# A change to a kernel

A Trainium2 kernel in Tile for eight cores. Each change is traced through the code before it is run; then its result is given, and at the end why.

## The inputs

From the reference program:

~~~python
D_MODEL = 1024
BATCH = 1
SEQ = 2048
DEPTH = 1
HEAD_DIM = 64
ATT_Q_HEADS = 6
ATT_KV_HEADS = 2
ATT_GROUP = ATT_Q_HEADS // ATT_KV_HEADS
RET_HEADS = 6
POOL_WIDTH = D_MODEL - (ATT_Q_HEADS + RET_HEADS) * HEAD_DIM
POOL_WINDOWS = (2, 4, 8, 16)
POOL_GROUPS = len(POOL_WINDOWS)
POOL_GROUP_WIDTH = POOL_WIDTH // POOL_GROUPS
WINDOW = 128
BLOCK = 128
RET_CHUNK = 128
N_BUCKETS = 32
MAX_DISTANCE = 128
D_FF = 4 * D_MODEL
RMS_EPS = 1e-6
ROPE_BASE = 10000.0
NEG_INF = -1e30
ATT_Q_W = ATT_Q_HEADS * HEAD_DIM
ATT_KV_W = ATT_KV_HEADS * HEAD_DIM
RET_W = RET_HEADS * HEAD_DIM
IN_SIZES = (ATT_Q_W, ATT_KV_W, ATT_KV_W, RET_W, RET_W, RET_W, RET_W, POOL_WIDTH)
IN_WIDTH = sum(IN_SIZES)
SPLIT_POINTS = tuple(int(v) for v in np.cumsum(IN_SIZES)[:-1])
MIX_WIDTH = ATT_Q_W + RET_W + POOL_WIDTH
kernel_name = "hybrid_swa_retention_pool_block"
_drawn_inputs = setup_float32
def setup_float32(seed: int = 0) -> dict:
    key = jax.random.key(0)
    ks = jax.random.split(key, 12)
    f32 = jnp.float32
    nrm = lambda k, s: jax.random.normal(k, s, dtype=f32)
    return {
        "x": nrm(ks[0], (BATCH, SEQ, D_MODEL)),
        "attn_norm_g": 1.0 + 0.1 * nrm(ks[1], (DEPTH, D_MODEL)),
        "w_in": nrm(ks[2], (DEPTH, D_MODEL, IN_WIDTH)) * D_MODEL ** -0.5,
        "attn_sinks": 0.5 * nrm(ks[3], (DEPTH, ATT_Q_HEADS)),
        "rel_bias": 0.5 * nrm(ks[4], (N_BUCKETS, ATT_Q_HEADS)),
        "pool_w": nrm(ks[5], (DEPTH, POOL_GROUPS, POOL_GROUP_WIDTH, POOL_GROUP_WIDTH)) * POOL_GROUP_WIDTH ** -0.5,
        "pool_scale": 1.0 + 0.1 * nrm(ks[6], (DEPTH, POOL_WIDTH)),
        "w_out": nrm(ks[7], (DEPTH, MIX_WIDTH, D_MODEL)) * MIX_WIDTH ** -0.5,
        "mlp_norm_g": 1.0 + 0.1 * nrm(ks[8], (DEPTH, D_MODEL)),
        "w_up": nrm(ks[9], (DEPTH, D_MODEL, D_FF)) * D_MODEL ** -0.5,
        "w_down": nrm(ks[10], (DEPTH, D_FF, D_MODEL)) * D_FF ** -0.5,
        "final_norm_g": 1.0 + 0.1 * nrm(ks[11], (D_MODEL,)),
    }
def setup_float32(seed=0):
    import zlib
    import numpy as np
    out = dict(_drawn_inputs(seed))
    spreads = {}
    factors = {'attn_sinks': 8.0}
    for name, (base, spread) in spreads.items():
        noise = np.random.default_rng([zlib.crc32(name.encode()), seed]).standard_normal(out[name].shape)
        drawn = base * np.exp(spread * noise) if base else spread * noise
        out[name] = __import__('jax').numpy.asarray(drawn.astype(out[name].dtype))
    for name, factor in factors.items():
        out[name] = (out[name] * factor).astype(out[name].dtype)
    return out
def setup_inputs():
    return {k: jnp.asarray(v).astype(jnp.bfloat16) for k, v in setup_float32(0).items()}
~~~

## The kernel

This version passes the check below. Parts that the changes do not touch are left out, as marked.

~~~python
from contextlib import ExitStack
import ml_dtypes
import numpy as np
import concourse.bass as bass
from concourse.kernels.custom_comms.operand import DstId, remote_transfer
from concourse.libnrt import TRN2_NUM_CORES_PER_NODE, PhysicalAddress, get_dma_mask_from_physical, logical_to_physical_core_id
from concourse import mybir
from concourse.masks import make_identity
F32 = mybir.dt.float32
BF = mybir.dt.bfloat16
AF = mybir.ActivationFunctionType
ALU = mybir.AluOpType
AX = mybir.AxisListType
ET = mybir.EngineType
EPS = 1e-6
MASK = 8e30
GROUPS = [list(range(8))]
def _gather_routes(slot):
    phys = [logical_to_physical_core_id(lg, slot, trn_type="TRN2") for lg in range(TRN2_NUM_CORES_PER_NODE)]
    routes = {}
    for lg, ph in enumerate(phys):
        dst = phys[lg - lg % 8]
        routes[ph] = (lg % 8, dst, get_dma_mask_from_physical(ph, dst))
    total = {}
    for ph, (_, dst, mask) in routes.items():
        if ph != dst:
            total[dst] = total.get(dst, 0) + bin(mask).count("1")
    return {ph: r + (total[r[1]],) for ph, r in routes.items()}
def input_shard_spec():
    return {}
def _bf(a):
    return np.ascontiguousarray(np.asarray(a, np.float32).astype(ml_dtypes.bfloat16))
def _gammas():
    return 1.0 - 2.0 ** (-5.0 - np.arange(6, dtype=np.float64))
def _rot_table():
    inv = (1.0 / (np.float32(10000.0) ** np.linspace(0.0, 1.0, 32, dtype=np.float32))).astype(np.float32)
    ang = (np.arange(2048, dtype=np.float32)[:, None] * inv[None, :]).astype(np.float32).astype(np.float64)
    t = (np.arange(2048) % 256).astype(np.float64)[:, None] + 1.0
    g = _gammas()[None, :]
    dec = np.stack([0.125 * g ** (-t), g ** t], axis=1)
    trig = np.stack([np.cos(ang), np.sin(ang)], axis=1)
    tab = dec[:, :, None, :, None] * trig[:, None, :, None, :]
    return _bf(tab.reshape(2048, 768))
def _mask_table():
    j = np.arange(128)[:, None]
    i = np.arange(128)[None, :]
    return _bf((i >= j).astype(np.float32))
# ... lines 48 to 66 left out
def _bucket_table():
    dist = np.arange(512) - 127
    n = np.maximum(dist, 0)
    large = 16 + (np.log(np.maximum(n, 1) / 16) / np.log(128 / 16) * 16).astype(np.int64)
    b = np.where(n < 16, n, np.minimum(large, 31))
    tab = np.zeros((33, 512), np.float32)
    ok = (dist >= 0) & (dist < 128)
    tab[b[ok], np.arange(512)[ok]] = -8.0
    tab[32, ~ok] = MASK
    return _bf(tab)
def kernel(tc, ins, outs):
# ... lines 78 to 85 left out
    skew_d = nc.dram_tensor("skew", [6, 512], BF)
# ... lines 87 to 90 left out
    ):
        def bank(shape, dt=F32):
            return pp.tile(shape, dt, name="bk", tag="bk")
        x_sb = keep.tile([128, 2, 1024], BF, name="x_sb")
        yT = keep.tile([128, 8, 256], BF, name="yT")
        x1 = keep.tile([128, 2, 1024], F32, name="x1")
        def wchunk(k, n):
            return keep.tile([128, k, n], BF, name="wch", tag="wch", bufs=13, padded_shape=[128, 4096 // n, n] if 4096 % n == 0 else None)
        ident = keep.tile([128, 128], BF, name="ident")
        cols = keep.tile([128, 18], F32, name="cols")
        epsc = keep.tile([128, 1], F32, name="epsc")
        r2 = keep.tile([128, 2], F32, name="r2")
        with tc.sbuf_pool(name="early", bufs=1) as ep, tc.sbuf_pool(name="tmp", bufs=2) as tp:
            xT = ep.tile([128, 8, 256], BF, name="xT")
            rows = ep.tile([18, 128], BF, name="rows")
            maskt = ep.tile([128, 128], BF, name="maskt")
            tri = maskt[:]
            cot = ep.tile([128, 50], F32, name="cot")
            rot = ep.tile([128, 2, 2, 2, 192], BF, name="rot")
            brev = ep.tile([128, 6, 3, 128], BF, name="brev")
            sink = ep.tile([128, 6], BF, name="sink")
            nsink = ep.tile([128, 6], F32, name="nsink")
            pw = ep.tile([128, 2, 128], BF, name="pw")
            buck = ep.tile([33, 512], BF, name="buck")
            relb = ep.tile([33, 6], BF, name="relb")
            rvec = ep.tile([6, 512], BF, name="rvec")
            def load_in(eng, lo, hi, parts=1, between=()):
                tl = wchunk(8, hi - lo)
                kn = 8 // parts
                for c in range(parts):
                    if c:
                        between[c - 1]()
                    (eng if c == 0 else sy).dma_start(out=tl[:, c * kn:(c + 1) * kn, :], in_=w_in[0, c * kn * 128:(c + 1) * kn * 128, lo:hi].rearrange("(k p) n -> p k n", p=128))
                return tl
            def cols_of(tiles):
                def w(kt, a, b):
                    for lo, tl in tiles:
                        n = tl.shape[2]
                        if lo <= a and b <= lo + n:
                            return tl[:, kt, a - lo:b - lo]
                    raise AssertionError((a, b))
                return w
            zero = ep.tile([128, 512], BF, name="zero")
# ... lines 134 to 138 left out
            def load_x():
                pid = sy.partition_id()
                tok0 = pid * 256
                regs.extend((pid, tok0))
                for b, lo, hi in ((0, 0, 512), (0, 512, 1024), (1, 0, 1024)):
                    sy.dma_start(out=x_sb[:, b, lo:hi], in_=x[0, bass.ds(tok0 + b * 128, 128), lo:hi])
            def load_small():
                s.dma_start(out=buck[:], in_=buck_d[:, :])
                s.dma_start(out=rows[0:8, :], in_=ins["attn_norm_g"][0, :].rearrange("(k p) -> k p", p=128))
                s.preload_act_table_set("natural_log_exp_and_others")
                load_x()
            w0l = load_in(s, 0, 256, 2, (load_small,))
            pid, tok0 = regs
            w0 = cols_of([(0, w0l), (256, load_in(sy, 256, 512, 2, (lambda: None,)))])
            v.memset(epsc[:], EPS)
            prev = (v.partition_id() + 7) % 8
            g.dma_start(out=rows[8:16, :], in_=ins["mlp_norm_g"][0, :].rearrange("(k p) -> k p", p=128))
# ... lines 156 to 158 left out
            def warm_up(n, w=512):
                for i in range(n):
                    pe.matmul(warm[:, 0:w], lhsT=zero[:, 0:128], rhs=zero[:, 0:w], start=True, stop=True)
# ... lines 162 to 165 left out
            sy.dma_start(out=skew_d[:, :], in_=rvec[:])
            w2k = load_in(sy, 1024, 1408, 2, (lambda: None,))
            sy.dma_start(out=cot[:], in_=core_d[bass.ds(pid * 128, 128), :])
            sy.dma_start(out=brev[:, :, 0:2, :].rearrange("p h a n -> p h (a n)"), in_=bass.AP(skew_d, 0, [[1, 128], [512, 6], [1, 256]]))
# ... lines 170 to 175 left out
            def load_out(c):
                if c:
                    wot.append(wchunk(4, 1024))
                sy.dma_start(out=wot[c][:], in_=w_out[0, c * 512:(c + 1) * 512, :].rearrange("(k p) n -> p k n", p=128))
            def load_up(c):
                sy.dma_start(out=wut[c][:], in_=w_up[0, :, c * 512:(c + 1) * 512].rearrange("(k p) n -> p k n", p=128))
            def load_down(c):
                wdt.append(wchunk(4, 1024))
                sy.dma_start(out=wdt[c][:], in_=w_down[0, c * 512:(c + 1) * 512, :].rearrange("(k p) n -> p k n", p=128))
            pc = bank([128, 18], BF)
            pe.transpose(pc[:, 0:8], rows[0:8, :], ident[0:8, 0:8])
            v.tensor_copy(out=cols[:, 0:8], in_=pc[:, 0:8])
            def x_tile(b):
                return x_sb[:, b - 1, :]
            ssq = ep.tile([128, 3], F32, name="ssq")
            rinv = ep.tile([128, 3], F32, name="rinv")
            nrinv = ep.tile([128, 3], F32, name="nrinv")
            lnt = ep.tile([128, 3], F32, name="lnt")
            rhl = ep.tile([128, 3, 2], BF, name="rhl")
            junk = tp.tile([128, 1024], BF, name="junk", tag="junk", bufs=1)
            def row_scale(lo, hi):
                s.activation(out=lnt[:, lo:hi], in_=ssq[:, lo:hi], func=AF.Ln, scale=1.0 / 1024, bias=epsc[:])
                s.activation(out=rinv[:, lo:hi], in_=lnt[:, lo:hi], func=AF.Exp, scale=-0.5)
            pts = {}
            def x_T(b, lo, hi):
                if (b, lo) not in pts:
                    pts[b, lo] = bank([128, hi - lo, 128], BF)
                for kt in range(lo, hi):
                    pe.transpose(pts[b, lo][:, kt - lo, :], x_tile(b)[:, kt * 128:(kt + 1) * 128], ident[:])
            def x_T_out(b, lo, hi, eng, base=None):
                p0 = lo if base is None else base
                pt = pts[b, p0]
                if eng is v:
                    v.tensor_tensor(out=xT[:, lo:hi, (b - 1) * 128:b * 128], in0=pt[:, lo - p0:hi - p0, :],
                                    in1=cols[:, lo:hi].unsqueeze(2).to_broadcast([128, hi - lo, 128]), op=ALU.mult)
                else:
                    for kt in range(lo, hi):
                        s.activation(out=xT[:, kt, (b - 1) * 128:b * 128], in_=pt[:, kt - p0, :], func=AF.Copy, scale=cols[:, kt:kt + 1])
            x_T(1, 0, 4)
            x_T(1, 4, 8)
# ... lines 216 to 219 left out
            x_T_out(1, 0, 2, v)
            x_T_out(1, 2, 4, v, 0)
            x_T_out(1, 4, 8, v)
            x_T_out(2, 0, 4, v)
            x_T_out(2, 6, 8, v)
            s.activation(out=junk[:], in_=x_tile(1), func=AF.Square, accum_out=ssq[:, 1:2])
            x_T_out(2, 4, 6, s)
            s.activation(out=junk[:], in_=x_tile(2), func=AF.Square, accum_out=ssq[:, 2:3])
            row_scale(1, 3)
            wdiag = ep.tile([128, 8, 128], BF, name="wdiag")
            Rb = ep.tile([128, 3, 128], BF, name="Rb")
            g.memset(pw[:], 0.0)
            for t in range(2):
                for hh in range(2):
                    g.dma_start(out=pw[hh * 64:hh * 64 + 64, t, hh * 64:hh * 64 + 64], in_=ins["pool_w"][0, 2 * t + hh, :, :])
            mine = ep.tile([128, 480], BF, name="mine")
            S_all = ep.tile([128, 8, 480], BF, name="S_all")
            halo = ep.tile([128, 288], BF, name="halo")
            coll = ExitStack()
            cc = coll.enter_context(tc.collective(replica_groups=GROUPS, shared_outs=[S_all[:]], sems=1))
            g.dma_start(out=maskt[:], in_=mask_d[:, :])
            g.tensor_tensor(out=wdiag[:], in0=ident[:].unsqueeze(1).to_broadcast([128, 8, 128]),
                            in1=cot[:, 6:14].unsqueeze(2).to_broadcast([128, 8, 128]), op=ALU.mult)
            rb = ep.tile([128, 384], F32, name="rb")
            kN = ep.tile([128, 384], BF, name="kN")
            kX = ep.tile([128, 384], BF, name="kX")
            qT = ep.tile([128, 3, 256], BF, name="qT")
            pq = [bank([128, 2, 256]), bank([128, 256])]
            def wmm(dst, w, lo, t0, t1=384, kts=range(8), first=True, last=True):
                for kt in kts:
                    pe.matmul(dst, lhsT=w(kt, lo, lo + 128), rhs=xT[:, kt, t0 - 128:t1 - 128], start=(first and kt == 0), stop=(last and kt == 7))
            prb = bank([128, 384])
            pka = bank([128, 384])
            pk = [bank([128, 384]), None]
            def rb_split(lo, hi):
                v.tensor_copy(out=rhl[:, lo:hi, 0], in_=rinv[:, lo:hi])
                v.tensor_tensor(out=rhl[:, lo:hi, 1], in0=rinv[:, lo:hi], in1=rhl[:, lo:hi, 0], op=ALU.subtract)
            def rb_mm(b):
                for i in range(2):
                    pe.matmul(prb[:, b * 128:(b + 1) * 128], lhsT=rhl[:, b, i:i + 1].to_broadcast([128, 128]), rhs=ident[:], start=(i == 0), stop=(i == 1))
            def tokmm(ps, b, w, lo, hi, kts=range(8)):
                for kt in kts:
                    pe.matmul(ps, lhsT=xT[:, kt, (b - 1) * 128:b * 128], rhs=w(kt, lo, hi), start=(kt == 0), stop=(kt == 7))
# ... lines 263 to 272 left out
            wmm(pka[:, 128:384], w0, 384, 128)
            v.scalar_tensor_tensor(out=qT[:, 0:2, :], in0=pq[0][:], scalar=-1.0, in1=rb[:, 128:384].unsqueeze(1).to_broadcast([128, 2, 256]), op0=ALU.mult, op1=ALU.mult)
            v.tensor_tensor(out=kN[:, 128:384], in0=pka[:, 128:384], in1=rb[:, 128:384], op=ALU.mult)
            v.scalar_tensor_tensor(out=qT[:, 2, :], in0=pq[1][:], scalar=-1.0, in1=rb[:, 128:384], op0=ALU.mult, op1=ALU.mult)
            tokmm(pk[0][:], 1, w2, 0, 384)
            sc = {}
            def score(h, b):
                p, hh = h // 2, h % 2
                gi = hh if h < 4 else h - 2
                if (gi, b) not in sc:
                    sc[gi, b] = bank([128, 2, 256])
                lo = hh * 64
                kk = kN if h // 3 == hh else kX
                pe.matmul(sc[gi, b][:, p % 2, :], lhsT=qT[lo:lo + 64, p, b * 128:(b + 1) * 128],
                          rhs=kk[lo:lo + 64, b * 128:b * 128 + 256], start=True, stop=True)
            negm = ep.tile([128, 2, 6], F32, name="negm")
            den = ep.tile([128, 2, 6], F32, name="den")
            esk = ep.tile([128, 2, 6], F32, name="esk")
            prob = [[ep.tile([128, 2, 256], BF, name=f"prob{b}{i}") for i in range(3)] for b in range(2)]
            def softmax(h, b):
                p, hh = h // 2, h % 2
                src = sc[hh if h < 4 else h - 2, b][:, p % 2, :]
                ns = tp.tile([128, 256], F32, name="nscore", tag="nscore", bufs=6)
                two = lambda t_: t_.rearrange("p (a n) -> p a n", a=2)
                v.tensor_tensor_reduce(out=two(ns[:]), in0=two(src), in1=brev[:, h, 1::-1, ::-1] if b else brev[:, h, 2::-2, ::-1],
                                       scale=0.125, scalar=nsink[:, h:h + 1], op0=ALU.add, op1=ALU.min, accum_out=negm[:, b, h:h + 1])
                dst = prob[b][hh][:, p, :] if h < 4 else prob[b][2][:, hh, :]
                s.activation(out=dst, in_=ns[:], func=AF.Exp, scale=-1.0, bias=negm[:, b, h:h + 1], accum_out=den[:, b, h:h + 1])
            def softmax_norm(b):
                v.tensor_tensor(out=esk[:, b, :], in0=negm[:, b, :], in1=nsink[:], op=ALU.subtract)
                s.activation(out=esk[:, b, :], in_=esk[:, b, :], func=AF.Exp)
                v.tensor_tensor(out=den[:, b, :], in0=den[:, b, :], in1=esk[:, b, :], op=ALU.add)
                v.reciprocal(out=den[:, b, :], in_=den[:, b, :])
            v.tensor_scalar(out=nsink[:], in0=sink[:], scalar1=-1.0, scalar2=None, op0=ALU.mult)
            for kv in range(2):
                s.copy(out=kX[64 - kv * 64:128 - kv * 64, 128:384], in_=kN[kv * 64:kv * 64 + 64, 128:384])
            g.tensor_scalar(out=nrinv[:, 1:3], in0=rinv[:, 1:3], scalar1=-1.0, scalar2=None, op0=ALU.mult)
            order = (2, 3, 0, 1, 5, 4)
            for h in order:
                score(h, 1)
            pk[1] = bank([128, 384])
            tokmm(pk[1][:], 2, w2, 0, 384)
            vR = ep.tile([128, 2, 384], BF, name="vR")
            kR = ep.tile([128, 2, 384], BF, name="kR")
            qR = ep.tile([128, 2, 384], BF, name="qR")
            kRT = ep.tile([128, 3, 256], BF, name="kRT")
            qRT = ep.tile([128, 3, 256], BF, name="qRT")
            vA = ep.tile([128, 2, 128], BF, name="vA")
            def rotary(ps, b, which, dst):
                ta = tp.tile([128, 384], BF, name="rota", tag="rota")
                tb = tp.tile([128, 384], BF, name="rotb", tag="rotb")
                pv = ps.rearrange("p (a two) -> p a two", two=2)
                tav, tbv, dv = (t_.rearrange("p (a two) -> p a two", two=2) for t_ in (ta[:], tb[:], dst))
                cosv = rot[:, b, which, 0, :].unsqueeze(2).to_broadcast([128, 192, 2])
                v.scalar_tensor_tensor(out=tav, in0=pv, scalar=rinv[:, b + 1:b + 2], in1=cosv, op0=ALU.mult, op1=ALU.mult)
                for e in range(2):
                    v.scalar_tensor_tensor(out=tbv[:, :, e], in0=pv[:, :, 1 - e], scalar=rinv[:, b + 1:b + 2], in1=rot[:, b, which, 1, :], op0=ALU.mult, op1=ALU.mult)
                g.tensor_tensor(out=dv[:, :, 0], in0=tav[:, :, 0], in1=tbv[:, :, 0], op=ALU.subtract)
                g.tensor_tensor(out=dv[:, :, 1], in0=tav[:, :, 1], in1=tbv[:, :, 1], op=ALU.add)
            g.tensor_copy(out=mine[:, 192:320], in_=kN[:, 256:384])
            g.memset(Rb[:], 0.0)
            for h in order:
                softmax(h, 1)
            v.tensor_scalar(out=brev[:, :, 2, :], in0=brev[:, :, 1, :], scalar1=cot[:, 46:47], scalar2=None, op0=ALU.add)
            rotary(pk[0][:], 0, 0, kR[:, 0, :])
            rotary(pk[1][:], 1, 0, kR[:, 1, :])
            for b in range(2):
                pv_ = bank([128, 384])
                tokmm(pv_[:], b + 1, w2, 384, 768)
                s.activation(out=vR[:, b, :], in_=pv_[:], func=AF.Copy, scale=rinv[:, b + 1:b + 2])
            u_ = ep.tile([128, 2, 272], BF, name="u_")
            s2 = ep.tile([128, 2, 272], F32, name="s2")
            s4 = ep.tile([128, 272], F32, name="s4")
            s8 = ep.tile([128, 272], F32, name="s8")
            win = ep.tile([128, 2, 256], F32, name="win")
            pooled = ep.tile([128, 2, 256], BF, name="pooled")
            def ret_q(b):
                pvq = bank([128, 384])
                tokmm(pvq[:], b + 1, w1, 128, 512)
                rotary(pvq[:], b, 1, qR[:, b, :])
            pT = {}
            def prob_T(b, i, eng):
                pt = bank([128, 2, 2, 128], BF)
                for m in range(2):
                    for jb in range(2):
                        pe.transpose(pt[:, m, jb, :], prob[b][i][:, m, jb * 128:(jb + 1) * 128], ident[:])
                t_ = pT[b, i] = ep.tile([128, 2, 2, 128], BF, name=f"pT{b}{i}")
                if eng is s:
                    s.copy(out=t_[:], in_=pt[:])
                else:
                    v.tensor_copy(out=t_[:], in_=pt[:])
            def rT(src, dst, b, eng):
                pt = bank([128, 3, 128], BF)
                for p in range(3):
                    pe.transpose(pt[:, p, :], src[:, b, p * 128:(p + 1) * 128], ident[:])
                if eng is s:
                    s.copy(out=dst[:, :, b * 128:(b + 1) * 128], in_=pt[:])
                else:
                    v.tensor_copy(out=dst[:, :, b * 128:(b + 1) * 128], in_=pt[:])
            gz = ep.tile([128, 2, 384], BF, name="gz")
            gn = ep.tile([128, 2, 384], F32, name="gn")
            pg = [None, None]
            def gate_in(b):
                pg[b] = bank([128, 384])
                tokmm(pg[b][:], b + 1, w3, 0, 384)
            def gate_copy(b):
                s.activation(out=gz[:, b, :], in_=pg[b][:], func=AF.Copy, scale=rinv[:, b + 1:b + 2])
            def gate_mid(b):
                v.tensor_scalar(out=gn[:, b, :], in0=pg[b][:], scalar1=nrinv[:, b + 1:b + 2], scalar2=40.0, op0=ALU.mult, op1=ALU.min)
                gate_copy(b)
            def gate_act(b, i):
                if i == 0:
                    s.activation(out=gn[:, b, :], in_=gn[:, b, :], func=AF.Exp)
                elif i == 1:
                    s.activation(out=gn[:, b, :], in_=gn[:, b, :], func=AF.Ln, bias=1.0)
                else:
                    s.activation(out=gn[:, b, :], in_=gn[:, b, :], func=AF.Exp, scale=-1.0)
            def gate_out(b):
                v.tensor_tensor(out=gz[:, b, :], in0=gz[:, b, :], in1=gn[:, b, :], op=ALU.mult)
            y = ep.tile([128, 2, 768], BF, name="y")
            st_ = ep.tile([128, 6, 384], BF, name="st_")
            ipss = {}
            def inner(p):
                pss = [bank([128, 384]), bank([128, 384])]
                for hh in range(2):
                    lo = hh * 64
                    pe.matmul(pss[hh][:, 0:256], lhsT=kRT[lo:lo + 64, p, 0:128], rhs=qRT[lo:lo + 64, p, 0:256], start=True, stop=True)
                for hh in range(2):
                    lo = hh * 64
                    pe.matmul(pss[hh][:, 256:384], lhsT=kRT[lo:lo + 64, p, 128:256], rhs=qRT[lo:lo + 64, p, 128:256], start=True, stop=True)
                ipss[p] = pss
            def inner_out(p):
                for hh in range(2):
                    h = 2 * p + hh
                    dst = st_[:, h, :].rearrange("p (a n) -> p a n", a=3)
                    src = ipss[p][hh][:].rearrange("p (a n) -> p a n", a=3)
                    v.tensor_tensor(out=dst[:, 0:3:2, :], in0=src[:, 0:3:2, :], in1=tri.unsqueeze(1).to_broadcast([128, 2, 128]), op=ALU.mult)
                    s.copy(out=dst[:, 1, :], in_=src[:, 1, :])
            apo = {}
            def att_out(b):
                po = bank([128, 6, 64])
                for h in range(6):
                    i, m = (h % 2, h // 2) if h < 4 else (2, h % 2)
                    for jb in range(2):
                        lo = (h // 3) * 64
                        val = halo[:, 128 + lo:192 + lo] if b + jb == 0 else vA[:, b + jb - 1, lo:lo + 64]
                        pe.matmul(po[:, h, :], lhsT=pT[b, i][:, m, jb, :], rhs=val, start=(jb == 0), stop=(jb == 1))
                apo[b] = po
            def att_scale(b):
                v.tensor_tensor(out=y[:, b, 0:384].rearrange("p (h d) -> p h d", h=6), in0=apo[b][:],
                                in1=den[:, b, :].unsqueeze(2).to_broadcast([128, 6, 64]), op=ALU.mult)
            def y_T(b, part, eng):
                pt = bank([128, 3, 128], BF)
                for p in range(3):
                    c = part * 384 + p * 128
                    pe.transpose(pt[:, p, :], y[:, b, c:c + 128], ident[:])
                dst = yT[:, part * 3:part * 3 + 3, b * 128:(b + 1) * 128]
                if eng is s:
                    s.copy(out=dst, in_=pt[:])
                else:
                    v.tensor_copy(out=dst, in_=pt[:])
            sq = [ep.tile([128, 6, 64], F32, name=f"sq{b}") for b in range(2)]
            ms = ep.tile([128, 2, 6], F32, name="ms")
            rpo = {}
            def ret_mm(b):
                po = rpo[b] = bank([128, 6, 64])
                for p in range(3):
                    pe.matmul(po[:, 2 * p:2 * p + 2, :].rearrange("p a b -> p (a b)"), lhsT=qRT[:, p, b * 128:(b + 1) * 128], rhs=Rb[:, p, :], start=True, stop=False)
                    for h in (2 * p, 2 * p + 1):
                        for jb in range(b + 1):
                            c = 256 if (b, jb) == (1, 1) else b * 128
                            pe.matmul(po[:, h, :], lhsT=st_[:, h, c:c + 128], rhs=vR[:, jb, h * 64:h * 64 + 64], start=False, stop=(jb == b and h % 2 == 1))
            def ret_sq(b):
                s.activation(out=sq[b][:], in_=rpo[b][:], func=AF.Square)
                v.tensor_reduce(out=ms[:, b, :], in_=sq[b][:], axis=AX.X, op=ALU.add)
            def ret_ms(b):
                s.activation(out=ms[:, b, :], in_=ms[:, b, :], func=AF.Ln, scale=1.0 / 64, bias=epsc[:])
                s.activation(out=ms[:, b, :], in_=ms[:, b, :], func=AF.Exp, scale=-0.5)
            def ret_gate(b):
                v.tensor_tensor(out=y[:, b, 384:768], in0=y[:, b, 384:768], in1=gz[:, b, :], op=ALU.mult)
            def ret_scale(b, gate=True):
                v.tensor_tensor(out=y[:, b, 384:768].rearrange("p (h d) -> p h d", h=6), in0=rpo[b][:], in1=ms[:, b, :].unsqueeze(2).to_broadcast([128, 6, 64]), op=ALU.mult)
                if gate:
                    ret_gate(b)
            ph = {}
            def proj(b, n, kts, last, first=True):
                if (b, n) not in ph:
                    ph[b, n] = bank([128, 512])
                for i, kt in enumerate(kts):
                    pe.matmul(ph[b, n][:], lhsT=yT[:, kt, b * 128:(b + 1) * 128], rhs=wot[kt // 4][:, kt % 4, n * 512:(n + 1) * 512],
                              start=(i == 0 and first and not last), stop=(last and i == len(kts) - 1))
            def pool_sums(a):
                e = 272 if a else 32
                c2, c4, c8 = (18, 20, 24) if a else (1, 3, 7)
                g.tensor_tensor(out=s2[:, :, c2:e], in0=u_[:, :, c2:e], in1=u_[:, :, c2 - 1:e - 1], op=ALU.add)
                g.tensor_tensor(out=s4[:, c4:e], in0=s2[:, 1, c4:e], in1=s2[:, 1, c4 - 2:e - 2], op=ALU.add)
            def pool_wins(a):
                e = 272 if a else 32
                c, c8 = a + 16, 24 if a else 7
                g.tensor_tensor(out=s8[64:128, c8:e], in0=s4[64:128, c8:e], in1=s4[64:128, c8 - 4:e - 4], op=ALU.add)
                g.tensor_tensor(out=win[64:128, 0, a:e - 16], in0=s2[64:128, 0, c:e], in1=s2[64:128, 0, c - 2:e - 2], op=ALU.add)
                g.tensor_tensor(out=win[0:64, 1, a:e - 16], in0=s4[0:64, c:e], in1=s4[0:64, c - 4:e - 4], op=ALU.add)
                g.tensor_tensor(out=win[64:128, 1, a:e - 16], in0=s8[64:128, c:e], in1=s8[64:128, c - 8:e - 8], op=ALU.add)
            def pool_out(a):
                e = 272 if a else 32
                g.tensor_copy(out=win[0:64, 0, a:e - 16], in_=s2[0:64, 0, a + 16:e])
                if not a:
                    g.tensor_tensor(out=win[:, :, 0:16], in0=win[:, :, 0:16], in1=cot[:, 14:46].rearrange("p (t n) -> p t n", t=2), op=ALU.mult)
                g.tensor_tensor(out=win[:, :, a:e - 16], in0=win[:, :, a:e - 16], in1=cot[:, 48:50].unsqueeze(2).to_broadcast([128, 2, e - 16 - a]), op=ALU.mult)
                g.tensor_tensor(out=pooled[:, :, a:e - 16], in0=win[:, :, a:e - 16], in1=u_[:, :, a + 16:e], op=ALU.subtract)
            for t in range(2):
                pup = bank([128, 256])
                wmm(pup[:], w4, t * 128, 128)
                v.tensor_tensor(out=u_[:, t, 16:272], in0=pup[:], in1=rb[:, 128:384], op=ALU.mult)
            g.tensor_copy(out=mine[:, 448:480].rearrange("p (t n) -> p t n", t=2), in_=u_[:, :, 256:272])
            pool_sums(16)
            prob_T(1, 0, s)
            prob_T(1, 1, v)
            prob_T(1, 2, s)
            pu = bank([128, 3, 128])
            for p in range(3):
                for b in range(2):
                    pe.matmul(pu[:, p, :], lhsT=kR[:, b, p * 128:(p + 1) * 128], rhs=vR[:, b, p * 128:(p + 1) * 128], start=(b == 0), stop=(b == 1))
            for hh in range(2):
                lo = hh * 64
                v.tensor_tensor(out=mine[lo:lo + 64, 0:192].rearrange("p (a b) -> p a b", a=3), in0=pu[lo:lo + 64, :, lo:lo + 64],
                                in1=cot[lo:lo + 64, 0:3].unsqueeze(2).to_broadcast([64, 3, 64]), op=ALU.mult)
            pva = bank([128, 2, 128])
            for b in (1, 0):
                tokmm(pva[:, b, :], b + 1, w1, 0, 128)
            s.activation(out=mine[:, 320:448], in_=pva[:, 1, :], func=AF.Copy, scale=rinv[:, 2:3])
            inc = cc.remote_dma_broadcast_einops(S_all[:], mine[:], remote_sem=cc.sems[0], repeat="R p f -> S p R f")
            for b in range(2):
                s.activation(out=vA[:, b, :], in_=pva[:, b, :], func=AF.Copy, scale=rinv[:, b + 1:b + 2])
            wot.append(wchunk(4, 1024))
            g.memset(wot[0][0:1, 0, 0:1], 0.0)
# ... lines 509 to 513 left out
            for c in range(8):
                load_down(c)
            softmax_norm(1)
            rT(kR, kRT, 0, s)
            rT(kR, kRT, 1, s)
            pool_wins(16)
            ret_q(0)
            ret_q(1)
            att_out(1)
            gate_in(0)
            att_scale(1)
            rT(qR, qRT, 0, v)
            rT(qR, qRT, 1, s)
            gate_mid(0)
            y_T(1, 0, s)
            pc = bank([128, 18], BF)
            pe.transpose(pc[:], rows[:], ident[0:18, 0:18])
            inner(0)
            inner_out(0)
            inner(1)
            cc.wait_inc(cc.sems[0], inc, acquire=[S_all[:]])
            coll.close()
            v.tensor_copy(out=halo[:], in_=S_all[:, bass.ds(prev, 1), 192:480].rearrange("p a f -> p (a f)"))
            v.tensor_copy(out=kN[:, 0:128], in_=halo[:, 0:128])
            for kv in range(2):
                s.copy(out=kX[64 - kv * 64:128 - kv * 64, 0:128], in_=halo[kv * 64:kv * 64 + 64, 0:128])
            g.tensor_tensor(out=u_[:, :, 0:16], in0=halo[:, 256:288].rearrange("p (t n) -> p t n", t=2), in1=cot[:, 47:48].unsqueeze(2).to_broadcast([128, 2, 16]), op=ALU.mult)
            pool_sums(0)
            pool_wins(0)
            pool_out(0)
            pool_out(16)
            inner_out(1)
            v.tensor_copy(out=cols[:, 8:18], in_=pc[:, 8:18])
            inner(2)
            inner_out(2)
            for i in range(3):
                gate_act(0, i)
            pR = bank([128, 3, 64])
            for r in range(8):
                pe.matmul(pR[:].rearrange("p a b -> p (a b)"), lhsT=wdiag[:, r, :], rhs=S_all[:, r, 0:192], start=(r == 0), stop=(r == 7))
            for h in order:
                score(h, 0)
            softmax(order[0], 0)
            for hh in range(2):
                lo = hh * 64
                v.tensor_tensor(out=Rb[lo:lo + 64, :, lo:lo + 64], in0=pR[lo:lo + 64, :, :], in1=cot[lo:lo + 64, 3:6].unsqueeze(2).to_broadcast([64, 3, 64]), op=ALU.mult)
            softmax(order[1], 0)
            gate_in(1)
            ret_mm(1)
            for h in order[2:4]:
                softmax(h, 0)
            s.activation(out=sq[1][:], in_=rpo[1][:], func=AF.Square)
            softmax(order[4], 0)
            gate_mid(1)
            proj(1, 0, (0, 1, 2), False)
            ret_mm(0)
            v.tensor_reduce(out=ms[:, 1, :], in_=sq[1][:], axis=AX.X, op=ALU.add)
            ret_ms(1)
            softmax(order[5], 0)
            prob_T(0, 0, s)
            prob_T(0, 1, v)
            proj(1, 1, (0, 1, 2), False)
            gate_act(1, 0)
            gate_act(1, 1)
            softmax_norm(0)
            prob_T(0, 2, s)
            gate_act(1, 2)
            ret_sq(0)
            ret_scale(1, False)
            gate_out(1)
            ret_gate(1)
            pm = bank([128, 2, 256])
            for t in range(2):
                pe.matmul(pm[:, t, :], lhsT=pw[:, t, :], rhs=pooled[:, t, :], start=True, stop=True)
            att_out(0)
            att_scale(0)
            for t in range(2):
                s.activation(out=yT[:, 6 + t, :], in_=pm[:, t, :], func=AF.Copy, scale=cols[:, 16 + t:17 + t])
            y_T(1, 1, v)
            ret_ms(0)
            gate_out(0)
            proj(1, 0, (6, 7), False, False)
            proj(1, 1, (6, 7), False, False)
            y_T(0, 0, s)
            ret_scale(0)
            proj(1, 0, (3, 4, 5), True)
            proj(1, 1, (3, 4, 5), True)
            proj(0, 0, (0, 1, 2, 6, 7), False)
            y_T(0, 1, s)
            proj(0, 1, (0, 1, 2, 6, 7), False)
        with tc.sbuf_pool(name="late", bufs=1, reuse_waits="tile") as lp:
            x1b = lp.tile([128, 2, 1024], BF, name="x1b", tag="x1b")
            x1T = lp.tile([128, 8, 256], BF, name="x1T", tag="x1T")
            aT = lp.tile([128, 32, 256], BF, name="aT")
            ss2 = lp.tile([128, 2], F32, name="ss2")
            junk2 = lp.tile([128, 1024], BF, name="junk2")
            pieces = ((0, 128, 1), (128, 64, 2), (192, 32, 4), (224, 32, 4))
            got = [lp.tile([128, 8, 1024 // ng], BF, name=f"got{i}") for i, (_, _, ng) in enumerate(pieces)]
            gfc = {ng: lp.tile([128, 1024 // ng], BF, name=f"gf{ng}") for ng in (1, 2, 4)}
            pair = {ng: lp.tile([128, 128], F32, name=f"pair{ng}") for ng in (4,)}
            last = len(pieces) - 1
            x1c = {i: lp.tile([128, 1024 // pieces[i][2]], F32, name=f"x1c{i}") for i in range(1, last)}
            rr2 = lp.tile([128, 2], F32, name="rr2")
            r2c = lp.tile([128, 4], F32, name="r2c")
            lr2c = lp.tile([128, 4], F32, name="lr2c")
# ... lines 619 to 622 left out
            for ng in (4,):
                m = 128 // ng
                for q in range(ng):
                    g.tensor_scalar(out=pair[ng][q * m:q * m + m, :].rearrange("p (a b) -> p a b", a=ng),
                                    in0=ident[q * m:q * m + m, q * m:q * m + m].unsqueeze(1).to_broadcast([m, ng, m]),
                                    scalar1=1.0 / 1024, scalar2=None, op0=ALU.mult)
            def x1_T(b, n):
                pt = bank([128, 4, 128], BF)
                for k in range(4):
                    kt = n * 4 + k
                    pe.transpose(pt[:, k, :], x1b[:, b, kt * 128:(kt + 1) * 128], ident[:])
                v.tensor_tensor(out=x1T[:, n * 4:n * 4 + 2, b * 128:(b + 1) * 128], in0=pt[:, 0:2, :],
                                in1=cols[:, 8 + n * 4:10 + n * 4].unsqueeze(2).to_broadcast([128, 2, 128]), op=ALU.mult)
                for k in range(2, 4):
                    kt = n * 4 + k
                    s.activation(out=x1T[:, kt, b * 128:(b + 1) * 128], in_=pt[:, k, :], func=AF.Copy, scale=cols[:, 8 + kt:9 + kt])
            def x1_out(b, n):
                sl = slice(n * 512, (n + 1) * 512)
                v.tensor_tensor(out=x1b[:, b, sl], in0=ph[b, n][:], in1=x_sb[:, b, sl], op=ALU.add)
            def x1_full(b, n):
                sl = slice(n * 512, (n + 1) * 512)
                v.tensor_tensor(out=x1[:, b, sl], in0=ph[b, n][:], in1=x_sb[:, b, sl], op=ALU.add)
            for i, (b, n) in enumerate(((1, 0), (1, 1), (0, 0), (0, 1))):
                if b == 0:
                    proj(b, n, (3, 4, 5), True)
                x1_out(b, n)
                if i in (1, 2):
# ... lines 650 to 652 left out
            def up(pz, t2, t0, t1):
                for t in range(2):
                    c = (t2 * 2 + t) * 128
                    for kt in range(8):
                        pe.matmul(pz[:, t, t0:t1], lhsT=wut[c // 512][:, kt, c % 512:c % 512 + 128], rhs=x1T[:, kt, t0:t1], start=(kt == 0), stop=(kt == 7))
            def relu2(pz, t2):
                rl = lp.tile([128, 2, 256], F32, name="rl", tag="rl", bufs=3)
                s.activation(out=rl[:], in_=pz[:], func=AF.Relu)
                v.tensor_tensor(out=aT[:, t2 * 2:t2 * 2 + 2, :], in0=pz[:], in1=rl[:], op=ALU.mult)
            pzs = [bank([128, 2, 256]) for _ in range(3)]
            up(pzs[0], 0, 128, 256)
# ... lines 664 to 668 left out
            for b in range(2):
                s.activation(out=junk2[:], in_=x1[:, b, :], func=AF.Square, accum_out=ss2[:, b:b + 1])
            for t2 in range(3):
                up(pzs[t2], t2, 0, 128)
                relu2(pzs[t2], t2)
            v.tensor_scalar(out=rr2[:], in0=ss2[:], scalar1=1.0 / 1024, scalar2=EPS, op0=ALU.mult, op1=ALU.add)
            v.reciprocal(out=r2[:], in_=rr2[:])
            for t2 in range(3, 16):
                pz = bank([128, 2, 256])
                up(pz, t2, 0, 256)
                relu2(pz, t2)
            for i, (t0, m, ng) in enumerate(pieces):
                w = 1024 // ng
                for q in range(ng if i else 0):
                    p0, b = t0 % 128, t0 // 128
                    if i < last:
                        g.tensor_copy(out=x1c[i][q * m:q * m + m, :], in_=x1[p0:p0 + m, b, q * w:(q + 1) * w])
                    g.tensor_copy(out=r2c[q * m:q * m + m, i:i + 1], in_=r2[p0:p0 + m, b:b + 1])
            x1p = lp.tile([128, 2, 1024], BF, name="x1p", tag="x1T")
            g.tensor_scalar(out=x1[:, 1, :], in0=x1[:, 1, :], scalar1=rr2[:, 1:2], scalar2=None, op0=ALU.mult)
            g.tensor_copy(out=x1p[:, 0, :], in_=x1[:, 1, :])
            g.tensor_tensor(out=x1p[:, 1, :], in0=x1[:, 1, :], in1=x1p[:, 0, :], op=ALU.subtract)
            s.activation(out=lr2c[:, last:last + 1], in_=r2c[:, last:last + 1], func=AF.Ln)
            obs = [lp.tile([128, 1024 // ng], BF, name=f"ob{i}") for i, (_, _, ng) in enumerate(pieces)]
            st3 = [lp.tile([128, 4], F32, name=f"st{i}") for i in range(len(pieces))]
            tgs = [lp.tile([128, 1024 // ng], F32, name=f"tg{i}") for i, (_, _, ng) in enumerate(pieces)]
            def down(i, mid=None):
                t0, m, ng = pieces[i]
# ... lines 697 to 701 left out
                for k2 in range(2 if i == last else 0):
                    for n in range(ng):
                        pe.matmul(pds[0][n * m:n * m + m, :], lhsT=ident[:, t0 - 128:t0 - 128 + m], rhs=x1p[:, k2, n * w:(n + 1) * w], start=(k2 == 0), stop=False)
                for kt in range(32):
                    if kt == 14 and mid is not None:
                        mid()
                    for n in range(max(ng, 2)):
# ... lines 709 to 711 left out
                if i == last:
                    s.activation(out=junk2[:, 0:w], in_=pds[0][:], func=AF.Square, scale=r2c[:, i:i + 1], accum_out=st3[i][:, 0:1])
                    v.tensor_tensor(out=tgs[i][:], in0=pds[0][:], in1=gfc[ng][:], op=ALU.mult)
                    return
                if i == 0:
                    x2 = lp.tile([128, 1024], F32, name="x2", tag="x1b")
                else:
                    x2 = lp.tile([128, w], F32, name=f"x2{i}", tag="x2", bufs=1, padded_shape=[128, 512])
                for n, pd in enumerate(pds):
                    sl = slice(n * 512, (n + 1) * 512) if i == 0 else slice(0, w)
                    xin = x1[:, 0, sl] if i == 0 else x1c[i][:]
                    v.scalar_tensor_tensor(out=x2[:, sl], in0=pd[:], scalar=r2[:, 0:1] if i == 0 else r2c[:, i:i + 1], in1=xin, op0=ALU.mult, op1=ALU.add)
                    s.activation(out=junk2[:, sl], in_=x2[:, sl], func=AF.Square, accum_out=st3[i][:, n:n + 1])
                    v.tensor_tensor(out=tgs[i][:, sl], in0=x2[:, sl], in1=gfc[ng][:, sl], op=ALU.mult)
            swp = [lp.tile([128, 4], F32, name=f"swp{i}") for i in range(len(pieces))]
            def scale(i):
                t0, m, ng = pieces[i]
                st = st3[i]
                if i == 0:
                    v.tensor_tensor(out=st[:, 2:3], in0=st[:, 0:1], in1=st[:, 1:2], op=ALU.add)
                    s.activation(out=st[:, 2:3], in_=st[:, 2:3], func=AF.Ln, scale=1.0 / 1024, bias=epsc[:])
                elif i < last:
                    for d in range(1, ng):
                        for q in range(ng):
                            o = (q + d) % ng * m
                            v.tensor_copy(out=swp[i][q * m:q * m + m, d - 1:d], in_=st[o:o + m, 0:1])
                    for d in range(1, ng):
                        v.tensor_tensor(out=st[:, 1:2], in0=st[:, 0:1] if d == 1 else st[:, 1:2], in1=swp[i][:, d - 1:d], op=ALU.add)
                    s.activation(out=st[:, 2:3], in_=st[:, 1:2], func=AF.Ln, scale=1.0 / 1024, bias=epsc[:])
                else:
# ... lines 742 to 774 left out
~~~

## The check

Each version is built for the chip and then run in the instruction-level simulator with its race detector on. The run must end, and the outputs must be finite and agree with the reference within bounds. A version can fail by a data race, a semaphore race, a deadlock, NaN or inf, wrong values, a read of memory that it has not written, or a refusal by the build. The simulator fills memory that was never written with NaN and refuses most reads of bytes that still belong to an earlier tile. Tile gives a tile its slot at its first write; tiles of one tag take their slots in the order in which the code first writes them, while other ready work may be reordered; a deadlock over slots is found when the kernel is built.

## Change 1, to the kernel above

~~~diff
--- before.py
+++ after.py
@@ -189,7 +189,8 @@
                 return x_sb[:, b - 1, :]
             ssq = ep.tile([128, 3], F32, name="ssq")
             rinv = ep.tile([128, 3], F32, name="rinv")
-            nrinv = ep.tile([128, 3], F32, name="nrinv")
+            hrinv = ep.tile([128, 3], F32, name="hrinv")
+            qrinv = ep.tile([128, 3], F32, name="qrinv")
             lnt = ep.tile([128, 3], F32, name="lnt")
             rhl = ep.tile([128, 3, 2], BF, name="rhl")
             junk = tp.tile([128, 1024], BF, name="junk", tag="junk", bufs=1)
@@ -226,6 +227,7 @@
             x_T_out(2, 4, 6, s)
             s.activation(out=junk[:], in_=x_tile(2), func=AF.Square, accum_out=ssq[:, 2:3])
             row_scale(1, 3)
+            s.preload_act_table_set("exp_and_others")
             wdiag = ep.tile([128, 8, 128], BF, name="wdiag")
             Rb = ep.tile([128, 3, 128], BF, name="Rb")
             g.memset(pw[:], 0.0)
@@ -306,7 +308,8 @@
             v.tensor_scalar(out=nsink[:], in0=sink[:], scalar1=-1.0, scalar2=None, op0=ALU.mult)
             for kv in range(2):
                 s.copy(out=kX[64 - kv * 64:128 - kv * 64, 128:384], in_=kN[kv * 64:kv * 64 + 64, 128:384])
-            g.tensor_scalar(out=nrinv[:, 1:3], in0=rinv[:, 1:3], scalar1=-1.0, scalar2=None, op0=ALU.mult)
+            g.tensor_scalar(out=hrinv[:, 1:3], in0=rinv[:, 1:3], scalar1=0.5, scalar2=None, op0=ALU.mult)
+            g.tensor_scalar(out=qrinv[:, 1:3], in0=rinv[:, 1:3], scalar1=4.0, scalar2=None, op0=ALU.mult)
             order = (2, 3, 0, 1, 5, 4)
             for h in order:
                 score(h, 1)
@@ -375,20 +378,10 @@
             def gate_in(b):
                 pg[b] = bank([128, 384])
                 tokmm(pg[b][:], b + 1, w3, 0, 384)
-            def gate_copy(b):
-                s.activation(out=gz[:, b, :], in_=pg[b][:], func=AF.Copy, scale=rinv[:, b + 1:b + 2])
-            def gate_mid(b):
-                v.tensor_scalar(out=gn[:, b, :], in0=pg[b][:], scalar1=nrinv[:, b + 1:b + 2], scalar2=40.0, op0=ALU.mult, op1=ALU.min)
-                gate_copy(b)
-            def gate_act(b, i):
-                if i == 0:
-                    s.activation(out=gn[:, b, :], in_=gn[:, b, :], func=AF.Exp)
-                elif i == 1:
-                    s.activation(out=gn[:, b, :], in_=gn[:, b, :], func=AF.Ln, bias=1.0)
-                else:
-                    s.activation(out=gn[:, b, :], in_=gn[:, b, :], func=AF.Exp, scale=-1.0)
+            def gate_act(b):
+                s.activation(out=gn[:, b, :], in_=pg[b][:], func=AF.Tanh, scale=hrinv[:, b + 1:b + 2])
             def gate_out(b):
-                v.tensor_tensor(out=gz[:, b, :], in0=gz[:, b, :], in1=gn[:, b, :], op=ALU.mult)
+                v.scalar_tensor_tensor(out=gz[:, b, :], in0=gn[:, b, :], scalar=1.0, in1=pg[b][:], op0=ALU.add, op1=ALU.mult)
             y = ep.tile([128, 2, 768], BF, name="y")
             st_ = ep.tile([128, 6, 384], BF, name="st_")
             ipss = {}
@@ -446,8 +439,8 @@
                 s.activation(out=sq[b][:], in_=rpo[b][:], func=AF.Square)
                 v.tensor_reduce(out=ms[:, b, :], in_=sq[b][:], axis=AX.X, op=ALU.add)
             def ret_ms(b):
-                s.activation(out=ms[:, b, :], in_=ms[:, b, :], func=AF.Ln, scale=1.0 / 64, bias=epsc[:])
-                s.activation(out=ms[:, b, :], in_=ms[:, b, :], func=AF.Exp, scale=-0.5)
+                g.tensor_scalar(out=ms[:, b, :], in0=ms[:, b, :], scalar1=64 * EPS, scalar2=-0.5, op0=ALU.add, op1=ALU.pow)
+                g.tensor_scalar(out=ms[:, b, :], in0=ms[:, b, :], scalar1=qrinv[:, b + 1:b + 2], scalar2=None, op0=ALU.mult)
             def ret_gate(b):
                 v.tensor_tensor(out=y[:, b, 384:768], in0=y[:, b, 384:768], in1=gz[:, b, :], op=ALU.mult)
             def ret_scale(b, gate=True):
@@ -524,13 +517,15 @@
             att_scale(1)
             rT(qR, qRT, 0, v)
             rT(qR, qRT, 1, s)
-            gate_mid(0)
+            gate_act(0)
             y_T(1, 0, s)
             pc = bank([128, 18], BF)
             pe.transpose(pc[:], rows[:], ident[0:18, 0:18])
+            v.tensor_copy(out=cols[:, 8:18], in_=pc[:, 8:18])
+            gate_out(0)
             inner(0)
-            inner_out(0)
             inner(1)
+            pool_out(16)
             cc.wait_inc(cc.sems[0], inc, acquire=[S_all[:]])
             coll.close()
             v.tensor_copy(out=halo[:], in_=S_all[:, bass.ds(prev, 1), 192:480].rearrange("p a f -> p (a f)"))
@@ -541,61 +536,53 @@
             pool_sums(0)
             pool_wins(0)
             pool_out(0)
-            pool_out(16)
+            inner_out(0)
             inner_out(1)
-            v.tensor_copy(out=cols[:, 8:18], in_=pc[:, 8:18])
-            inner(2)
-            inner_out(2)
-            for i in range(3):
-                gate_act(0, i)
+            for h in order:
+                score(h, 0)
+            softmax(order[0], 0)
+            softmax(order[1], 0)
             pR = bank([128, 3, 64])
             for r in range(8):
                 pe.matmul(pR[:].rearrange("p a b -> p (a b)"), lhsT=wdiag[:, r, :], rhs=S_all[:, r, 0:192], start=(r == 0), stop=(r == 7))
-            for h in order:
-                score(h, 0)
-            softmax(order[0], 0)
             for hh in range(2):
                 lo = hh * 64
                 v.tensor_tensor(out=Rb[lo:lo + 64, :, lo:lo + 64], in0=pR[lo:lo + 64, :, :], in1=cot[lo:lo + 64, 3:6].unsqueeze(2).to_broadcast([64, 3, 64]), op=ALU.mult)
-            softmax(order[1], 0)
             gate_in(1)
+            softmax(order[2], 0)
+            softmax(order[3], 0)
+            inner(2)
+            inner_out(2)
+            softmax(order[4], 0)
+            softmax(order[5], 0)
+            gate_act(1)
+            proj(1, 0, (0, 1, 2), False)
+            prob_T(0, 0, s)
             ret_mm(1)
-            for h in order[2:4]:
-                softmax(h, 0)
+            ret_mm(0)
             s.activation(out=sq[1][:], in_=rpo[1][:], func=AF.Square)
-            softmax(order[4], 0)
-            gate_mid(1)
-            proj(1, 0, (0, 1, 2), False)
-            ret_mm(0)
+            prob_T(0, 1, v)
             v.tensor_reduce(out=ms[:, 1, :], in_=sq[1][:], axis=AX.X, op=ALU.add)
             ret_ms(1)
-            softmax(order[5], 0)
-            prob_T(0, 0, s)
-            prob_T(0, 1, v)
+            prob_T(0, 2, s)
+            softmax_norm(0)
+            gate_out(1)
+            ret_sq(0)
             proj(1, 1, (0, 1, 2), False)
-            gate_act(1, 0)
-            gate_act(1, 1)
-            softmax_norm(0)
-            prob_T(0, 2, s)
-            gate_act(1, 2)
-            ret_sq(0)
-            ret_scale(1, False)
-            gate_out(1)
-            ret_gate(1)
+            ret_scale(1)
+            ret_ms(0)
             pm = bank([128, 2, 256])
             for t in range(2):
                 pe.matmul(pm[:, t, :], lhsT=pw[:, t, :], rhs=pooled[:, t, :], start=True, stop=True)
+            for t in range(2):
+                s.activation(out=yT[:, 6 + t, :], in_=pm[:, t, :], func=AF.Copy, scale=cols[:, 16 + t:17 + t])
             att_out(0)
             att_scale(0)
-            for t in range(2):
-                s.activation(out=yT[:, 6 + t, :], in_=pm[:, t, :], func=AF.Copy, scale=cols[:, 16 + t:17 + t])
-            y_T(1, 1, v)
-            ret_ms(0)
-            gate_out(0)
+            y_T(1, 1, s)
             proj(1, 0, (6, 7), False, False)
-            proj(1, 1, (6, 7), False, False)
             y_T(0, 0, s)
             ret_scale(0)
+            proj(1, 1, (6, 7), False, False)
             proj(1, 0, (3, 4, 5), True)
             proj(1, 1, (3, 4, 5), True)
             proj(0, 0, (0, 1, 2, 6, 7), False)
@@ -684,6 +671,7 @@
                     if i < last:
                         g.tensor_copy(out=x1c[i][q * m:q * m + m, :], in_=x1[p0:p0 + m, b, q * w:(q + 1) * w])
                     g.tensor_copy(out=r2c[q * m:q * m + m, i:i + 1], in_=r2[p0:p0 + m, b:b + 1])
+            s.preload_act_table_set("natural_log_exp_and_others")
             x1p = lp.tile([128, 2, 1024], BF, name="x1p", tag="x1T")
             g.tensor_scalar(out=x1[:, 1, :], in0=x1[:, 1, :], scalar1=rr2[:, 1:2], scalar2=None, op0=ALU.mult)
             g.tensor_copy(out=x1p[:, 0, :], in_=x1[:, 1, :])
~~~

### Trace

1. The hunks in order.
- Tiles: `nrinv` goes; `hrinv` and `qrinv` come, each [128,3] F32 in `ep`.
- `preload_act_table_set("exp_and_others")` follows `row_scale(1, 3)`.
- Two GpSimd `tensor_scalar` calls fill columns 1:3 of the new tiles.
- `gate_copy`, `gate_mid` and the three-step `gate_act` become one Tanh out of PSUM; `gate_out` now reads `gn` and `pg[b]`.
- `ret_ms` moves from ScalarE Ln/Exp to two GpSimd ops, one with `ALU.pow`.
- Reordering: the `cols[:, 8:18]` copy, `gate_out(0)` and `pool_out(16)` move ahead of `cc.wait_inc`; `inner_out(0)` moves behind it; scores, `pR`, `inner(2)`, `ret_mm`, `prob_T` and `proj` are shuffled, all in tag `bk`.
- A second preload restores the log set before the last phase.

2. Is the gate algebra right? With r = `rinv`, g = pg·r and silu(g) = g·0.5·(1 + tanh(g/2)). `gate_act` gives gn = tanh(pg·0.5r). `gate_out` gives (gn + 1)·pg, which lacks the factor 0.5r. `ret_ms` formerly gave (S/64 + eps)^-0.5 = 8·(S + 64·eps)^-0.5. The new version gives (S + 64·EPS)^-0.5 · 4r, and 8·0.5r = 4r. `ret_scale` multiplies by `ms` and `ret_gate` by `gz`, so the product is the old one. Only a power-of-two and row factor has moved between bf16 intermediates. The sum of squares S is not negative, so the pow base is at least 6.4e-5 and finite. The old clamp at 40 guarded Exp; Tanh is bounded.

3. Are the new operands legal? `gate_out` has one PSUM tensor (`pg[b]`) and one SBUF tensor (`gn`), within the Trainium skill's PSUM rule that VectorE takes at most one PSUM input. It writes bf16 to SBUF. `gate_act` reads PSUM on ScalarE with a [128,1] F32 scale, a form already used for `vR`. The GpSimd ops touch only `ms`, `rinv`, `hrinv` and `qrinv`, all in SBUF. The [128,1] scalar on GpSimd has the form of `scalar1=rr2[:, 1:2]`. The Trainium skill does not say whether GpSimd takes `pow`; no printed line speaks against it, so a small doubt stays here.

4. Who writes the new names before they are read? `hrinv[:, 1:3]` and `qrinv[:, 1:3]` come from `rinv[:, 1:3]`, which `row_scale(1, 3)` writes. Readers use column b+1: 1 for b=0, 2 for b=1. Column 0 stays unwritten and unread. No printed line still reads `nrinv`, `gate_copy` or `gate_mid`.

5. Are the activation tables covered? Between the preloads, printed ScalarE functions are Square, Copy, Exp, Tanh and Relu; both Ln uses there are gone. The Trainium skill's ScalarE page lists exp and tanh in `exp_and_others`, and cheap functions in every set. That page also warns that a missing function gives wrong numbers without a fault, but says a compiler pass puts a load before each activation that needs one. The later Ln calls on `r2c` and `st` are written after the second preload. A preload drifting in the schedule would therefore cost time only.

6. Can tag `bk` deadlock? Its buffer count is left out; eight 2 KiB banks is the ceiling. Live tiles in code order:
- `pg[0]` lives from `gate_in(0)` through `gate_out(0)`. With it come `apo[1]` until `att_scale(1)`, and `qR` transposes, `y_T` and `pc`, each short. Both `pg[0]` and `pc` close before `inner(0)`.
- `inner(0)` and `inner(1)`: 4 banks across the collective wait. Their readers, `inner_out(0)` and `inner_out(1)`, precede `score(h, 0)` in code and need no new bank.
- Scores for b=0: h=2,0 share gi 0; h=3,1 share gi 1; h=4 is gi 2; h=5 is gi 3. That is 4 banks. `pR` makes 5.
- `Rb` frees `pR`; `gate_in(1)` makes 5. `softmax(order[2])` and `softmax(order[3])` (h=0,1) free gi 0 and 1, leaving 3.
- `inner(2)` makes 5, then 3 after `inner_out(2)`; h=5 and h=4 leave only `pg[1]`.
- `ph[1,0]`, the two `rpo` and one `prob_T`: 5. `gate_out(1)` frees `pg[1]`; then `ph[1,1]` gives 4. `ret_scale(1)` frees one; `pm`, `apo` and the `y_T` tiles pass singly.
The peak is 5, and every holder's last reader stands before the first allocation that could need its slot. The cycle does not form.

7. Does `pool_out(16)` before the wait read halo data? With a=16 and e=272 it reads `s2[0:64, 0, 32:272]`, `win[:, :, 16:256]` and `u_[:, :, 32:272]`. `pool_sums(16)` writes `s2` from 18, `pool_wins(16)` writes the other `win` quarters from 16, and `u_[:, t, 16:272]` comes from `pup`. All are written earlier. The later `pool_sums(0)` writes `s2` columns 1:32 and `pool_out(0)` writes `win`/`pooled` 0:16, disjoint from those. GpSimd core order across partitions is not an issue here: Tile emits semaphores.

8. Does the shuffled tail still follow its producers? `ret_mm(1)` runs its h loop over 0 to 5, reading all of `st_`; `inner_out(2)` now precedes it, as does the `Rb` write. `ms[1]`: Square of `rpo[1]`, `tensor_reduce`, `ret_ms(1)`, `ret_scale(1)`, with `gate_out(1)` before the last. `ms[0]`: `ret_sq(0)`, `ret_ms(0)`, then `ret_scale(0)`; `gz[0]` was written before `inner(0)`. `prob_T(0, 0)` reads heads 0 and 2, `prob_T(0, 1)` heads 1 and 3, `prob_T(0, 2)` heads 4 and 5, all after the six softmaxes. `softmax_norm(0)` precedes `att_scale(0)`.

9. Do the accumulation groups hold? `ph[1,0]` sees kts (0,1,2) with start, (6,7) with start false, and (3,4,5) with stop. `ph[1,1]` has the same sequence. Each owns its bank, so no other `first_mm` clears its bits. `yT[:, 6:8]` is written before (6,7), needing `cols[:, 16:18]`, copied from `pc` earlier than before. `y_T(1, 1, s)` precedes (3,4,5). The groups are complete.

10. Could the weight slots be affected? `gate_in(1)` is still the last reader of `w3`, and the `load_down` DMAs queue behind such releases. `gate_in(1)`, `score` and `inner(2)` need nothing from those loads; `proj` uses `wot`. No new wait points backwards. Lines of `down` and `scale` are partly left out and unchanged.

11. No fault was found. The riskiest new access is `gate_out`'s late second read of `pg[b]` in PSUM, closed because `gate_out(1)` stands ahead of `proj(1, 1, ...)` with at most five banks live. The residual doubts are `pow` on GpSimd and the second table set. A pass is forecast.

Verdict before the run: it passes the check (chance of passing: 83 in 100).

### Result

The version was refused by the build.

~~~text
AssertionError: tensor_scalar on nc.gpsimd: op0=add and op1=pow must each be one of bypass, add, subtract, mult, max, min, is_equal, is_gt, is_ge, is_le, is_lt, the Pool engine's TENSOR_SCALAR op set (neuron-cc: NCC_IXCG966 "Instruction engine check failed (Pool)"; a bit-vector op pair is a Vector-engine-only form there, NCC_IBIR766). not_equal and the bit-vector ops run on nc.vector.tensor_scalar; divide, pow, mod and abs_max on neither engine's tensor_scalar
~~~

## Trying a fix

The message refuses `op0=add` with `op1=pow` in a `tensor_scalar` on `nc.gpsimd`; pow is outside that engine's list, and VectorE's `tensor_scalar` lacks it too. The only printed call with this pair is the first line of the new `ret_ms`. Step 3 doubted that op but forecast that it would build. A repair must supply the inverse root elsewhere, with the factor that `gate_out` leaves out. ScalarE's Ln and Exp give (S/64 + eps)^-0.5. Multiplied by 0.5r from `hrinv`, this equals the intended 4r·(S + 64·eps)^-0.5, so `qrinv` has no use. Since `ret_ms` again needs Ln, the log-set preload belongs behind the last Tanh, `gate_act(1)`. The Tanh gate and the new order stay. No other printed GpSimd call uses pow.

~~~diff
--- before.py
+++ after.py
@@ -191,5 +191,4 @@
             rinv = ep.tile([128, 3], F32, name="rinv")
             hrinv = ep.tile([128, 3], F32, name="hrinv")
-            qrinv = ep.tile([128, 3], F32, name="qrinv")
             lnt = ep.tile([128, 3], F32, name="lnt")
             rhl = ep.tile([128, 3, 2], BF, name="rhl")
@@ -310,5 +309,4 @@
                 s.copy(out=kX[64 - kv * 64:128 - kv * 64, 128:384], in_=kN[kv * 64:kv * 64 + 64, 128:384])
             g.tensor_scalar(out=hrinv[:, 1:3], in0=rinv[:, 1:3], scalar1=0.5, scalar2=None, op0=ALU.mult)
-            g.tensor_scalar(out=qrinv[:, 1:3], in0=rinv[:, 1:3], scalar1=4.0, scalar2=None, op0=ALU.mult)
             order = (2, 3, 0, 1, 5, 4)
             for h in order:
@@ -440,6 +438,7 @@
                 v.tensor_reduce(out=ms[:, b, :], in_=sq[b][:], axis=AX.X, op=ALU.add)
             def ret_ms(b):
-                g.tensor_scalar(out=ms[:, b, :], in0=ms[:, b, :], scalar1=64 * EPS, scalar2=-0.5, op0=ALU.add, op1=ALU.pow)
-                g.tensor_scalar(out=ms[:, b, :], in0=ms[:, b, :], scalar1=qrinv[:, b + 1:b + 2], scalar2=None, op0=ALU.mult)
+                s.activation(out=ms[:, b, :], in_=ms[:, b, :], func=AF.Ln, scale=1.0 / 64, bias=epsc[:])
+                s.activation(out=ms[:, b, :], in_=ms[:, b, :], func=AF.Exp, scale=-0.5)
+                g.tensor_scalar(out=ms[:, b, :], in0=ms[:, b, :], scalar1=hrinv[:, b + 1:b + 2], scalar2=None, op0=ALU.mult)
             def ret_gate(b):
                 v.tensor_tensor(out=y[:, b, 384:768], in0=y[:, b, 384:768], in1=gz[:, b, :], op=ALU.mult)
@@ -557,4 +556,5 @@
             softmax(order[5], 0)
             gate_act(1)
+            s.preload_act_table_set("natural_log_exp_and_others")
             proj(1, 0, (0, 1, 2), False)
             prob_T(0, 0, s)
@@ -672,5 +672,4 @@
                         g.tensor_copy(out=x1c[i][q * m:q * m + m, :], in_=x1[p0:p0 + m, b, q * w:(q + 1) * w])
                     g.tensor_copy(out=r2c[q * m:q * m + m, i:i + 1], in_=r2[p0:p0 + m, b:b + 1])
-            s.preload_act_table_set("natural_log_exp_and_others")
             x1p = lp.tile([128, 2, 1024], BF, name="x1p", tag="x1T")
             g.tensor_scalar(out=x1[:, 1, :], in0=x1[:, 1, :], scalar1=rr2[:, 1:2], scalar2=None, op0=ALU.mult)
~~~

The refused op pair is gone; every replacement has a form that the passing kernel already used, and the remaining GpSimd op is a plain multiply. The product of norm and gate is algebraically unchanged. No PSUM bank is added, and two small SBUF operands disappear. The risks are table-set handling around the moved preload and a slot or ordering fault in the shuffled code that the early build error hid. Neither shows in the printed lines, so a pass is likely. Chance of passing: 84 in 100.

The patched version passed the check.

The run confirms that the build accepts `ret_ms` without pow and that the values agree; it was not run on a chip. The patch cures the fault but returns the root to ScalarE and ends the `exp_and_others` stretch at `gate_act(1)`. The preload's move was not tested alone. "two small SBUF operands disappear" is wrong: one tile, `qrinv`, does. The forecast of a pass stands in step 11, not step 3.

## Why change 1 failed

The rule that decides is the builder's: both ops of a `tensor_scalar` must be in the op set of the engine that runs it, and legal operands do not excuse an op outside the set. It comes from the assertion itself. Before the change `ret_ms` took its root through ScalarE's Ln and Exp, so no such op reached that instruction.

On a chip. The build refuses this version, so no program exists and nothing reaches a chip.

The trace in hindsight. Step 3 went wrong. It reached the deciding op and wrote "no printed line speaks against it, so a small doubt stays here". That closes a legality check on the absence of a rule, and step 11 then forecast a pass.

The printed code offered a warning. Every other printed `tensor_scalar`, on either engine, uses only `mult`, `add` or `min`, and the `ret_ms` of the kernel before the change takes its -0.5 power on ScalarE. `pow` therefore had no precedent in this instruction form. That pattern raises the suspicion; knowing the builder's op set decides it.

Step 2's algebra holds, and the patched version rests on it: the factor 0.5r still has to reach `ms`. Step 6's count holds as well. The four banks of `inner(0)` and `inner(1)` have their last readers in `inner_out(0)` and `inner_out(1)`, ahead of `score(h, 0)`, and `gate_in(1)` stands after both `Rb` writes, the last readers of `pR`. Step 8 slips in a detail: `ret_mm(1)` reads columns 128:384 of `st_` for all six heads, not all of it. The order that the step draws from this holds.

To carry over. When a change introduces an ALU op that no other instruction of that form and engine in the kernel uses, check the op against that instruction's own op set: here the operands of the `tensor_scalar` on GpSimd were legal, and `pow` alone was refused.
